# A change to a kernel

A Trainium2 kernel in raw Bass. Each change is traced through the code before it is run; then its result is given, and at the end why.

## The inputs

From the reference program:

~~~python
D_MODEL = 1024
BATCH = 1
SEQ = 1024
DEPTH = 1
DEC_BATCH = 1
DEC_SEQ = 32
PAST_LEN = 512
CHUNK = 64
LEFT_CHUNKS = 8
D_MIX = D_MODEL
D_ATTN = D_MIX // 2
D_POOL = D_MIX - D_ATTN
HEAD_DIM = 64
N_HEADS = D_ATTN // HEAD_DIM
ATTN_SCALE = HEAD_DIM ** -0.5
REL_CLIP = 128
N_REL = 2 * REL_CLIP + 1
POOL_WINDOWS = (2, 4, 8, 16)
N_POOL_GROUPS = len(POOL_WINDOWS)
POOL_GROUP_DIM = D_POOL // N_POOL_GROUPS
POOL_HIST = max(POOL_WINDOWS) - 1
D_IN = 3 * D_ATTN + D_POOL
D_FF = 4 * D_MODEL
D_PLE = 256
EPS = 1e-6
NEG_INF = -1e30
kernel_name = "hybrid_chunk_band_attn_pool_streaming_step"
_drawn_inputs = setup_inputs
def setup_inputs(seed: int = 0) -> dict:
    key = jax.random.key(seed)
    ks = jax.random.split(key, 32)
    f32 = jnp.float32
    kv_win = min(LEFT_CHUNKS * CHUNK, PAST_LEN)
    def nrm(k, shape, scale):
        return scale * jax.random.normal(k, shape, f32)
    def gain(k, n):
        return 1.0 + 0.05 * jax.random.normal(k, (DEPTH, n), f32)
    return {
        "x_prompt": nrm(ks[0], (BATCH, SEQ, D_MODEL), 1.0),
        "x_sample": nrm(ks[1], (DEC_BATCH, DEC_SEQ, D_MODEL), 1.0),
        "cache_k": nrm(ks[2], (DEPTH, DEC_BATCH, kv_win, N_HEADS, HEAD_DIM), 1.0),
        "cache_v": nrm(ks[3], (DEPTH, DEC_BATCH, kv_win, N_HEADS, HEAD_DIM), 1.0),
        "state_pool": nrm(ks[4], (DEPTH, DEC_BATCH, POOL_HIST, D_POOL), 1.0),
        "p_prompt": nrm(ks[5], (DEPTH, BATCH, SEQ, D_PLE), 1.0),
        "p_sample": nrm(ks[6], (DEPTH, DEC_BATCH, DEC_SEQ, D_PLE), 1.0),
        "g_mix_pre": gain(ks[7], D_MODEL),
        "g_mix_post": gain(ks[8], D_MODEL),
        "g_ff_pre": gain(ks[9], D_MODEL),
        "g_ff_post": gain(ks[10], D_MODEL),
        "g_ple_post": gain(ks[11], D_MODEL),
        "w_in": nrm(ks[12], (DEPTH, D_MODEL, D_IN), D_MODEL ** -0.5),
        "rel_bias": nrm(ks[13], (DEPTH, N_HEADS, N_REL), 0.1),
        "w_pool": nrm(ks[14], (DEPTH, N_POOL_GROUPS, POOL_GROUP_DIM, POOL_GROUP_DIM), POOL_GROUP_DIM ** -0.5),
        "pool_scale": 1.0 + 0.1 * jax.random.normal(ks[15], (DEPTH, D_POOL), f32),
        "w_out": nrm(ks[16], (DEPTH, D_MIX, D_MODEL), D_MIX ** -0.5),
        "w_ff1": nrm(ks[17], (DEPTH, D_MODEL, D_FF), D_MODEL ** -0.5),
        "w_ff2": nrm(ks[18], (DEPTH, D_FF, D_MODEL), D_FF ** -0.5),
        "w_ple": nrm(ks[19], (DEPTH, D_PLE, D_MODEL), D_PLE ** -0.5),
        "w_ple_gate": nrm(ks[20], (DEPTH, D_MODEL, D_MODEL), D_MODEL ** -0.5),
    }
def setup_inputs(seed=0):
    import zlib
    import numpy as np
    out = dict(_drawn_inputs(seed))
    spreads = {}
    factors = {'rel_bias': 7.813}
    for name, (base, spread) in spreads.items():
        noise = np.random.default_rng([zlib.crc32(name.encode()), seed]).standard_normal(out[name].shape)
        drawn = base * np.exp(spread * noise) if base else spread * noise
        out[name] = __import__('jax').numpy.asarray(drawn.astype(out[name].dtype))
    for name, factor in factors.items():
        out[name] = (out[name] * factor).astype(out[name].dtype)
    return out
~~~

## The kernel

This version passes the check below. Parts that the changes do not touch are left out, as marked.

~~~python
from contextlib import ExitStack
import concourse.bass as bass
from concourse import mybir
F32 = mybir.dt.float32
F32R = mybir.dt.float32r
ALU = mybir.AluOpType
ACT = mybir.ActivationFunctionType
P = 128
D_MODEL = 1024
KT = D_MODEL // P
SEQ, DEC = 1024, 32
TOK = SEQ + DEC
NB, BW = 3, TOK // 3
CHUNK, LEFT = 64, 512
N_HEADS, HEAD = 8, 64
PAIRS = N_HEADS // 2
WIN = LEFT + 2 * CHUNK
CACHE = 512
SKEYS = CACHE + DEC
EXT = WIN + P - 1
# ... lines 21 to 23 left out
UCOLS = HIST + SEQ + HIST + DEC
FF_CHUNKS = 4
EPS = 1e-6
NEG = -1e30
QSCALE = HEAD ** -0.5
ABLK = ((0, 384), (384, 384), (768, 288))
# ... lines 30 to 35 stand in the diff
D_GATE = D_FF + 2 * KT * FF_CHUNKS
D_END = D_GATE + KT
W_OF_D = 3 * PAIRS
R_OF_D = 4 * PAIRS
N_RAW = D_END + R_OF_D
GAIN_ROWS = PAIRS + (D_END - D_OUT) // 2
def n_tiles(u):
    return min(u + 1, 5) if u < SAMPLE_UNIT else 5
def unit_no(j, u):
# ... lines 45 to 55 stand in the diff
          y_t, k_new, v_new, pool_p, pool_s):
    bias_rows = nc.dram_tensor("bias_rows", (N_HEADS, P, WIN), F32, kind="Internal").ap()
    TILE = TOK * 4
    ACTS = KT * TILE
    base = 16512
    def at(name, shape, off, dt=F32):
# ... lines 62 to 71 left out
    mh = at("mh", [KT, TOK], o_mh, F32R)
    ml = at("ml", [KT, TOK], o_ml, F32R)
# ... lines 74 to 81 left out
    tb = at("tb", [4, 384], o_tb)
# ... lines 83 to 85 left out
    ident = at("ident", [P], o_const + 512)
# ... lines 87 to 91 left out
    row_sum = at("row_sum", [2], o_const + 2912)
    inv_sum = at("inv_sum", [2], o_const + 2944)
    q_h = [at(f"q_h{h}", [2, 384], o_mh + h * 3072, F32R) for h in range(2)]
    q_l = [at(f"q_l{h}", [2, 384], o_mh + (2 + h) * 3072, F32R) for h in range(2)]
    kk = [at(f"kk{h}", [TOK], o_mh + 12288 + h * TILE, F32R) for h in range(2)]
# ... lines 97 to 100 left out
    pt_h = at("pt_h", [5, 256], o_y, F32R)
    pt_l = at("pt_l", [5, 256], o_y + 5120, F32R)
    prob = at("prob", [2, WIN], o_y + 10240)
# ... lines 104 to 106 left out
    kc = [at(f"kc{h}", [CACHE], o_y + 24576 + h * 2048, F32R) for h in range(2)]
    wh3 = at("wh3", [KT, P], o_ss, F32R)
    wl3 = at("wl3", [KT, P], o_y + 28672, F32R)
# ... lines 110 to 119 left out
    p_raw = at("p_raw", [2, TOK], o_ml)
    xsum2 = at("xsum2", [KT, TOK], o_ml)
    with ExitStack() as ctx:
        ps = ctx.enter_context(nc.psum_tensor("ps", [P, 8, 512], F32))
        flat = ps[:, :, :].rearrange("p a b -> p (a b)")
        def dense_ps(s):
            return ps[:, NB * s:NB * s + NB, 0:BW]
        def blocks(t):
# ... lines 128 to 136 stand in the diff
        raw_in = [sem("raw_in0"), sem("raw_in1")]
        vecs_in, pool_w_in, state_in, gains_in = sem("vecs_in"), sem("pool_w_in"), sem("state_in"), sem("gains_in")
        rows_in, corners_in, bias_in, bias_s_in = sem("rows_in"), sem("corners_in"), sem("bias_in"), sem("bias_s_in")
        p_in, wp_in = sem("p_in"), sem("wp_in")
        k_out, v_out, u_out, y_out = sem("k_out"), sem("v_out"), sem("u_out"), sem("y_out")
        const_made = sem("const_made")
        w_gained, w_high, w_low = sem("w_gained"), sem("w_high"), sem("w_low")
        x_high, x_low, x_sq = sem("x_high"), sem("x_low"), sem("x_sq")
        stat_mm, stat_var, stat_root, stat_inv = sem("stat_mm"), sem("stat_var"), sem("stat_root"), sem("stat_inv")
        tile_mm, tile_out = sem("tile_mm"), sem("tile_out")
# ... lines 147 to 153 stand in the diff
        scaled, added, xsum_put = sem("scaled"), sem("added"), sem("xsum_put")
        sq_done, hid_high, hid_low = sem("sq_done"), sem("hid_high"), sem("hid_low")
        p_high, p_low, wp_high, wp_low = sem("p_high"), sem("p_low"), sem("wp_high"), sem("wp_low")
        ple_mm, gate_put, gated, zeroed, carried = sem("ple_mm"), sem("gate_put"), sem("gated"), sem("zeroed"), sem("carried")
        block = ctx.enter_context(nc.Block())
        def apart(eng):
            eng.sem_inc(carried, 1)
# ... lines 161 to 178 left out
        def _(sp):
# ... lines 180 to 200 left out
            rows = bias_rows.rearrange("h p c -> p h c")
# ... lines 202 to 231 left out
        def _(pe):
# ... lines 233 to 236 left out
            def dense_k(s, k, a_hi, a_lo):
                for b in range(NB):
                    mm = split3(ps[:, NB * s + b, 0:BW], wh[s][:, k, :], wl[s][:, k, :],
                                a_hi[:, k, b * BW:(b + 1) * BW], a_lo[:, k, b * BW:(b + 1) * BW],
                                k == 0, k == KT - 1)
                return mm
            def weights_ready(r):
                pe.wait_ge(w_high, r + 1)
                pe.wait_ge(w_low, r + 1)
            def dense_tile(d, s, a_hi, a_lo):
                weights_ready(d + R_OF_D)
                pe.wait_ge(tile_out, d - 1)
                for k in range(KT):
                    mm = dense_k(s, k, a_hi, a_lo)
                mm.then_inc(tile_mm, 1)
            def first_tile(r, d_free, stage, stats):
# ... lines 253 to 255 left out
                for k in range(KT):
                    pe.wait_ge(x_high, KT * stage + k + 1)
                    pe.wait_ge(x_low, KT * stage + k + 1)
                    mm = dense_k(0, k, xh, xl)
                    if k == KT - 1:
                        mm.then_inc(tile_mm, 1)
                    if stats:
                        pe.wait_ge(x_sq, KT * stage + k + 1)
                        for b in range(NB):
                            mm = pe.matmul(ps[:, NB + b, 0:BW], ones[:, :], xsq[:, k, b * BW:(b + 1) * BW],
                                           start=(k == 0), stop=(k == KT - 1))
                        if k == KT - 1:
                            mm.then_inc(stat_mm, 1)
            def out_stats(n):
                pe.wait_ge(sq_sum, KT * n + 1)
                for b in range(NB):
                    mm = pe.matmul(ps[:, b, 0:BW], ones[:, :], ss[:, b * BW:(b + 1) * BW], start=True, stop=True)
                mm.then_inc(stat_mm, 1)
            pe.wait_ge(const_made, 4)
            first_tile(0, 0, 0, True)
            def u_tile(g):
# ... lines 277 to 281 left out
                for k in range(KT):
                    mm = dense_k(g % 2, k, xh, xl)
                mm.then_inc(tile_mm, 1)
            def pool_tile(g):
# ... lines 286 to 288 left out
                for b in range(NB):
                    mm = pe.matmul(ps[:, NB * (g % 2) + b, 0:BW], pool_w[:, g, :], diff[:, b * BW:(b + 1) * BW],
                                   start=True, stop=True)
                mm.then_inc(pool_mm, 1)
# ... lines 293 to 299 left out
            def proj(j, c, half):
                t, (tok, n) = c % 3, ABLK[c // 3]
                out = ps[:, c % 2, 0:n]
                if half == 0:
                    if c < 3:
# ... lines 305 to 311 stand in the diff
                for k in range(4 * half, 4 * half + 4):
                    mm = split3(out, a_wh[t][:, k, :], a_wl[t][:, k, :], xh[:, k, tok:tok + n], xl[:, k, tok:tok + n],
                                k == 0, k == KT - 1)
                if half:
                    mm.then_inc(blk_mm, 1)
            def turn_v(j, c):
                tok, n = ABLK[c // 3]
                pe.wait_ge(blk_t, block_no(j, c))
                for i in range(0, n, P):
                    m = min(P, n - i)
                    mm = pe.transpose(ps[0:m, c % 2, i:i + P], tb[:, 1, i:i + m], ident[:, :])
                mm.then_inc(v_turn, 1)
# ... lines 324 to 389 stand in the diff
                    elif i < 4:
                        vh, vl = vc_h[:, i, :], vc_l[:, i, :]
                    else:
                        rows = DEC
                        vh, vl = v_h[0:DEC, 8, :], v_l[0:DEC, 8, :]
                    mm = split3(pv_ps[:, 0:cols], vh, vl, pt_h[0:rows, i, 0:cols], pt_l[0:rows, i, 0:cols],
                                i == 0, i == n - 1)
                mm.then_inc(pv_mm, 1)
            def slot(j, c, unit, prev):
                if c is not None:
                    if isinstance(j, int) and j == 0 and c == 0:
# ... lines 401 to 413 left out
            def out_tile(d, s, first):
                weights_ready(d + R_OF_D)
                pe.wait_ge(tile_out, d - 1)
                for k in range(KT):
                    if first:
                        pe.wait_ge(mix_high, k + 1)
                        pe.wait_ge(mix_low, k + 1)
                    mm = dense_k(s, k, mh, ml)
                mm.then_inc(tile_mm, 1)
# ... lines 423 to 429 stand in the diff
                for s in range(2):
                    dense_tile(2 * i + (D_OUT + s), s, mh, ml)
            pe.wait_ge(tile_out, D_FF - 1)
            out_stats(1)
            pe.wait_ge(tile_out, D_FF)
            pe.wait_ge(stat_var, 2)
            first_tile(D_FF + R_OF_D, 0, 1, True)
            pe.wait_ge(stat_var, 3)
            dense_tile(D_FF + 1, 1, xh, xl)
            with pe.Fori(1, KT // 2) as i:
# ... lines 440 to 448 stand in the diff
                with pe.Fori(0, KT // 2) as i:
                    for s in range(2):
                        dense_tile(2 * KT * c + 2 * i + (D_FF + s), s, xh, xl)
                second(c)
            pe.wait_ge(tile_out, D_GATE - 1)
            out_stats(2)
            def ple_tile(m, s, first=False):
# ... lines 456 to 459 left out
                else:
                    weights_ready(d + R_OF_D)
                    pe.wait_ge(gate_put, m)
                    for k in range(KT):
                        for b in range(NB):
                            mm = split3(ps[:, b, 0:BW], wh[s][:, k, :], wl[s][:, k, :],
                                        xh[:, k, b * BW:(b + 1) * BW], xl[:, k, b * BW:(b + 1) * BW],
                                        k == 0, k == KT - 1)
                    mm.then_inc(tile_mm, 1)
                if first:
                    pe.wait_ge(tile_out, D_GATE)
# ... lines 471 to 474 left out
                for k in range(2):
                    for b in range(NB):
                        mm = split3(ps[:, NB + b, 0:BW], wp_h[s][:, k, :], wp_l[s][:, k, :],
                                    p_h[:, k, b * BW:(b + 1) * BW], p_l[:, k, b * BW:(b + 1) * BW],
                                    k == 0, k == 1)
                mm.then_inc(ple_mm, 1)
# ... lines 481 to 488 left out
        def _(act):
            def act_copy(out, in_):
                return act.activation(out, in_, ACT.Copy)
            def split_high(w, r, s, hi):
                act.wait_ge(w_gained, w + 1)
                act_copy(hi[:, :, :], w_raw[s][:, :, :]).then_inc(w_high, 1)
            def ahead(d, s):
                act.wait_ge(tile_mm, d + 1)
# ... lines 497 to 503 left out
            def x_parts(stage, k, squares):
                act_copy(xh[:, k, :], y[:, k, :]).then_inc(x_high, 1)
# ... lines 506 to 516 left out
            for g in range(GROUPS):
                act.wait_ge(tile_mm, g + 1)
                split_high(g + 2, g + 2, g % 2, wh[g % 2])
                act.wait_ge(tile_out, g + 1)
                act.dma_start(pool_p[g], u_ext[:, SEQ:SEQ + HIST]).then_inc(u_out, 16)
# ... lines 522 to 524 left out
                if g == GROUPS - 1:
                    split_high(W_U + 2, W_U + 2, 0, wh3)
                if g >= 1:
                    act.wait_ge(pool_mm, g)
                    act.activation(mix[:, GROUPS + g - 1, :].rearrange("p (a b) -> p a b", a=NB), dense_ps((g - 1) % 2),
                                   ACT.Identity, scale=vec[:, 3, g - 1:g]).then_inc(pool_put, 1)
            act.wait_ge(pool_mm, GROUPS)
            act.activation(mix[:, 2 * GROUPS - 1, :].rearrange("p (a b) -> p a b", a=NB), dense_ps(1),
                           ACT.Identity, scale=vec[:, 3, GROUPS - 1:GROUPS]).then_inc(pool_put, 1)
# ... lines 534 to 540 stand in the diff
                        o0 = 0 if b == 1 else 256
                        act.dma_start(v_new[bass.ds(j, 1), :, o0:o0 + n - n0].rearrange("a p c -> (a p) c"),
# ... lines 543 to 563 stand in the diff
                if b < 2:
                    act_copy(v_h[:, 3 * b:3 * b + 3, :],
                             ps[:, c % 2, 0:384].rearrange("p (t d) -> p t d", d=P)).then_inc(blk_high, 1)
                else:
# ... lines 568 to 582 stand in the diff
                    for h in range(2):
                        act.wait_ge(s_max, head_no(j, u, h))
                        act.activation(prob[:, h, lo:WIN], prob[:, h, lo:WIN], ACT.Exp, scale=-1.0,
                                       bias=neg_max[:, h:h + 1], accum_out=row_sum[:, h:h + 1]).then_inc(s_exp, 1)
                else:
                    act.wait_ge(s_max, head_no(j, u, 0))
                    act.activation(prob[0:64, 0, 0:SKEYS], prob[0:64, 0, 0:SKEYS], ACT.Exp, scale=-1.0,
                                   bias=neg_max[0:64, 0:1], accum_out=row_sum[0:64, 0:1]).then_inc(s_exp, 1)
            def put_mix(j, u):
                act.wait_ge(pv_mm, unit_no(j, u))
                tok, n = P * u, (P if u < SAMPLE_UNIT else DEC)
# ... lines 594 to 597 left out
            def split_cache(j):
                r = 4 * j + W_U + 3
                act.wait_ge(raw_in[1], 16 * (2 * j + 4))
                if not isinstance(j, int) or j > 0:
                    act.wait_ge(pv_mm, UNITS * j)
                raw = w_raw[1][:, :, :].rearrange("p k n -> p (k n)")
                for h in range(2):
                    rr = slice(64 * h, 64 * h + 64)
                    act_copy(kc[h][rr, :], raw[rr, 0:CACHE])
                act_copy(vc_h[:, :, :], raw[:, CACHE:2 * CACHE].rearrange("p (t d) -> p t d", d=P)).then_inc(w_high, 1)
# ... lines 608 to 617 stand in the diff
                if prev:
                    turned_high(*prev)
                if c is not None and c % 3 == 2:
                    v_high(j, c - 1)
                if unit:
# ... lines 623 to 629 stand in the diff
                        act.wait_ge(blk_mm, block_no(j, 6))
                        split_high(3 * j + W_U + 3, 0, 0, wh[0])
                    if c == 8:
                        act.wait_ge(blk_mm, block_no(j, 7))
                        split_high(3 * j + W_U + 4, 0, 1, wh[1])
            act.wait_ge(corners_in, 16 * 2 * N_HEADS)
            attention(act, slot)
            act.wait_ge(mix_put, UNITS * PAIRS)
            act.wait_ge(pool_put, GROUPS)
            act.wait_ge(k_out, 32 * PAIRS)
            act.wait_ge(v_out, 32 * PAIRS)
            for k in range(KT):
                act_copy(mh[:, k, :], mix[:, k, :]).then_inc(mix_high, 1)
            def out_step(d, s):
# ... lines 644 to 647 left out
                act.activation(blocks(tmp[:, :]), dense_ps(s), ACT.Square).then_inc(tile_out, 1)
# ... lines 649 to 658 left out
            def hidden_step(d, s, n, m):
                ahead(d, s)
                act.wait_ge(tile_out, d + 1)
                act.activation(tmp[:, :], tmp[:, :], ACT.Square).then_inc(sq_done, 1)
                act.wait_ge(sq_done, n + 1)
                act_copy(mh[:, bass.ds(m, 1), :].rearrange("p a t -> p (a t)"), tmp[:, :]).then_inc(hid_high, 1)
            def ff_chunk(c, last):
# ... lines 666 to 668 left out
                with act.Fori(0, KT // 2) as i:
                    for s in range(2):
                        d = 2 * KT * c + 2 * i + (D_FF + KT + s)
                        ahead(d, s)
                        if last:
                            m = 2 * i + s
                            act.wait_ge(tile_out, d + 1)
# ... lines 676 to 713 left out
        def _(dve):
            def sub(out, a, b):
                return dve.tensor_tensor(out, a, b, ALU.subtract)
            def split_low(r, s, hi, lo):
                dve.wait_ge(w_high, r + 1)
                sub(lo[:, :, :], w_raw[s][:, :, :], hi[:, :, :]).then_inc(w_low, 1)
# ... lines 720 to 745 left out
            for g, w in enumerate(POOL_WINDOWS):
                dve.wait_ge(tile_mm, g + 1)
# ... lines 748 to 755 left out
                dve.tensor_copy(u_ext[:, S0:S0 + HIST], state[:, g, :]).then_inc(tile_out, 1)
# ... lines 757 to 759 left out
                dve.wait_ge(tile_out, g + 1)
# ... lines 761 to 771 left out
                for o0, c0, n in ((0, HIST, SEQ), (SEQ, S0 + HIST, DEC)):
                    last = dve.scalar_tensor_tensor(out=diff[:, o0:o0 + n], in0=a[:, c0:c0 + n], scalar=1.0 / w,
                                                    in1=u_ext[:, c0:c0 + n], op0=ALU.mult, op1=ALU.subtract)
# ... lines 775 to 777 left out
                dve.tensor_tensor(diff[:, 0:w - 1], a[:, HIST:HIST + w - 1], inv_n[:, 0:w - 1], ALU.mult)\
                    .then_inc(u_run, 1)
                runs += 1
                dve.wait_ge(u_run, runs)
                sub(diff[:, 0:w - 1], diff[:, 0:w - 1], u_ext[:, HIST:HIST + w - 1]).then_inc(u_diff, 1)
            def block_t(j, c):
# ... lines 784 to 791 stand in the diff
                        dve.wait_ge(stores, 32 * j)
                    dve.tensor_tensor(tb[:, t, 0:n], ps[:, c % 2, 0:n], rb[:, tok:tok + n], ALU.mult).then_inc(blk_t, 1)
                else:
                    dve.scalar_tensor_tensor(out=tb[:, t, 0:n], in0=ps[:, c % 2, 0:n], scalar=QSCALE,
                                             in1=rb[:, tok:tok + n], op0=ALU.mult, op1=ALU.mult).then_inc(blk_t, 1)
            def block_low(j, c):
# ... lines 798 to 815 stand in the diff
                dve.wait_ge(blk_high, high_no(j, c, 0))
                if b < 2:
                    sub(v_l[:, 3 * b:3 * b + 3, :], ps[:, c % 2, 0:384].rearrange("p (t d) -> p t d", d=P),
                        v_h[:, 3 * b:3 * b + 3, :]).then_inc(blk_low, 1)
                else:
# ... lines 821 to 864 stand in the diff
                for h in range(2):
                    r, o = slice(64 * h, 64 * h + 64), slice(64 - 64 * h, 128 - 64 * h)
                    sub(kc[h][o, :], raw[r, 0:CACHE], kc[h][r, :])
                sub(vc_l[:, :, :], raw[:, CACHE:2 * CACHE].rearrange("p (t d) -> p t d", d=P), vc_h[:, :, :])\
                    .then_inc(w_low, 1)
            def slot(j, c, unit, prev):
# ... lines 871 to 881 stand in the diff
                    block_low(j - 1, 8)
                if prev:
                    turned_low(*prev)
                if c is not None and c % 3 == 2:
                    v_low(j, c - 1)
# ... lines 887 to 893 stand in the diff
                        split_low(4 * j + W_U + 4, 0, wh[0], wl[0])
                    if c == 8:
                        split_low(4 * j + W_U + 5, 1, wh[1], wl[1])
            attention(dve, slot)
            for k in range(KT):
                dve.wait_ge(mix_high, k + 1)
                sub(ml[:, k, :], mix[:, k, :], mh[:, k, :]).then_inc(mix_low, 1)
            with dve.Fori(0, KT // 2) as i:
                for s in range(2):
                    ahead(2 * i + (D_OUT + s), s)
            def new_x(stage, n, g):
                variance(n, ss, dense_ps(0))
                inverse(n, ss)
                for k in range(KT + 2):
                    if k < KT:
                        dve.scalar_tensor_tensor(out=y[:, k, :], in0=y[:, k, :], scalar=vec[:, g, k:k + 1],
                                                 in1=ss[:, :], op0=ALU.mult, op1=ALU.mult).then_inc(scaled, 1)
                    if k >= 2 and stage < 3:
                        dve.wait_ge(x_high, KT * stage + k - 1)
                        sub(xl[:, k - 2, :], y[:, k - 2, :], xh[:, k - 2, :]).then_inc(x_low, 1)
# ... lines 914 to 916 left out
            def hidden_step(d, s, n, m):
                dve.wait_ge(tile_mm, d + 1)
                if not (isinstance(n, int) and n == 0):
                    dve.wait_ge(hid_low, n)
                    dve.wait_ge(hid_high, n)
                dve.scalar_tensor_tensor(out=blocks(tmp[:, :]), in0=dense_ps(s), scalar=0.0, in1=blocks(rb[:, :]),
                                         op0=ALU.max, op1=ALU.mult).then_inc(tile_out, 1)
                ahead(d, s)
                dve.wait_ge(hid_high, n + 1)
                sub(ml[:, bass.ds(m, 1), :].rearrange("p a t -> p (a t)"), tmp[:, :],
                    mh[:, bass.ds(m, 1), :].rearrange("p a t -> p (a t)")).then_inc(hid_low, 1)
            def ff_chunk(c, peel=False):
# ... lines 929 to 934 left out
                with dve.Fori(0, KT // 2) as i:
                    for s in range(2):
# ... lines 937 to 941 left out
                        else:
                            dve.wait_ge(tile_out, d - KT)
                            dve.tensor_tensor(ym, ym, dense_ps(s), ALU.add).then_inc(tile_out, 1)
# ... lines 945 to 953 left out
            sub(p_l[:, :, :], p_raw[:, :, :], p_h[:, :, :]).then_inc(p_low, 1)
            wp_part(0, 0)
            wp_part(1, 1)
            def gate_step(m, s, more):
# ... lines 958 to 961 left out
                dve.tensor_tensor(blocks(y[:, bass.ds(m, 1), :].rearrange("p a t -> p (a t)")), dense_ps(1),
                                  blocks(tmp[:, :]), ALU.mult).then_inc(gated, 1)
# ... lines 964 to 972 left out
        def _(pool):
            pool.memset(ones[:, :], 1.0).then_inc(const_made, 1)
            pool.memset(ident[:, :], 0.0).then_inc(const_made, 1)
            pool.memset(neg[:, :], NEG).then_inc(const_made, 1)
            pool.wait_ge(const_made, 2)
            pool.affine_select(out=ident[:, :], in_=ident[:, :], compare_op=ALU.not_equal, fill=1.0, base=0,
# ... lines 979 to 981 left out
            def gain_tile(arrived, s, row):
                pool.wait_ge(raw_in[s], 16 * arrived)
                apart(pool)
                g = gain[:, bass.ds(row, 1), :].rearrange("p a k -> p (a k)").unsqueeze(2).to_broadcast([P, KT, P])
                pool.tensor_tensor(w_raw[s][:, :, :], w_raw[s][:, :, :], g, ALU.mult).then_inc(w_gained, 1)
            for w in range(W_U + 3):
# ... lines 988 to 1007 stand in the diff
                        pool.tensor_copy(q_s[:, part, h, DEC * h:DEC * h + DEC], q[h][:, 0, 256:256 + DEC])\
                            .then_inc(qs_put, 1)
            def slot(j, c, unit, prev):
                if unit:
# ... lines 1012 to 1014 left out
                if c is not None and c >= 6:
# ... lines 1016 to 1024 left out
            pool.wait_ge(blk_mm, BLOCKS * PAIRS)
# ... lines 1026 to 1028 left out
            with pool.Fori(0, KT // 2) as i:
                for s in range(2):
# ... lines 1031 to 1033 left out
                    pool.wait_ge(tile_out, m + D_OUT + 1)
                    sum_squares(m)
            def new_x(stage, parts):
                pool.wait_ge(xsum_put, KT * stage)
                for k in range(KT):
                    pool.wait_ge(scaled, KT * (stage - 1) + k + 1)
                    pool.tensor_tensor(y[:, k, :], y[:, k, :], parts[:, k, :], ALU.add).then_inc(added, 1)
# ... lines 1041 to 1045 left out
            pool.wait_ge(tile_mm, D_GATE - KT)
# ... lines 1047 to 1067 left out
def kernel(**inputs):
# ... lines 1069 to 1073 left out
    def feature_major(prompt, sample):
        return np.concatenate([prompt, sample], 0).T.reshape(-1, P, TOK)
    def tiles(w):
        k, m = w.shape
        return w.reshape(k // P, P, m // P, P).transpose(2, 1, 0, 3).reshape(m // P, P, -1)
    w_in = tiles(a["w_in"][0])
    q, k, v, u = (w_in[4 * i:4 * i + 4] for i in range(4))
# ... lines 1081 to 1087 stand in the diff
    stream.append(tiles(a["w_ple_gate"][0]))
    w_stream = np.concatenate(stream, 0)
    def columns(g):
        return g.reshape(-1, P).T
    none = np.full((P, KT), one)
    rows = [columns(a["g_mix_pre"][0])] * PAIRS + [none] * 4
    rows += ([columns(a["g_ff_pre"][0])] * 4 + [none] * 4) * FF_CHUNKS + [none] * 4
    gains = np.stack(rows, 1)
# ... lines 1096 to 1124 left out
~~~

## The check

Each version is built for the chip and then run in the instruction-level simulator with its race detector on. The run must end, and the outputs must be finite and agree with the reference within bounds. A version can fail by a data race, a semaphore race, a deadlock, NaN or inf, wrong values, a read of memory that it has not written, or a refusal by the build. The simulator fills memory that was never written with NaN and refuses most reads of bytes that still belong to an earlier tile.

## Change 1, to the kernel above

~~~diff
--- before.py
+++ after.py
@@ -30,6 +30,7 @@
 SAMPLE_UNIT = SEQ // P
 UNITS = SAMPLE_UNIT + 1
 BLOCKS = 9
+Q, V, K = 0, 1, 2
 W_U = GROUPS
 D_OUT = 4
 D_FF = D_OUT + KT
@@ -45,11 +46,13 @@
     return UNITS * j + u + 1
 def head_no(j, u, h):
     return (2 * UNITS - 1) * j + 2 * u + h + 1
-def turned_no(j, u, part):
-    return 14 * j + (u if u <= 4 else 4 + 2 * (u - 4)) + part + 1
+def turned_no(j, u):
+    return 15 * j + (u + 1 if u < 3 else 3 + 2 * (u - 2))
+def second_no(j, u):
+    return SAMPLE_UNIT * j + min(u, SAMPLE_UNIT - 1) + 1
 def block_no(j, c):
     return BLOCKS * j + c + 1
-HIGH_COPIES = (2, 1, 4)
+HIGH_COPIES = (4, 1, 2)
 def high_no(j, c, n):
     return 21 * j + 7 * (c // 3) + sum(HIGH_COPIES[:c % 3]) + n + 1
 def build(nc, x_t, p_t, w_stream, w_ple, gains, vecs, w_pool, state_t, bias_ext,
@@ -128,9 +131,11 @@
             return t.rearrange("p (a b) -> p a b", a=NB)
         def score_cols(h):
             return 2 * 512 + (128 if h == 0 else 768)
-        turned = flat[:, 5 * 512:7 * 512]
-        turned4 = flat[:, 7 * 512 + 256:8 * 512]
-        pv_ps = flat[:, 7 * 512:7 * 512 + 256]
+        SAMPLE_COL = 2 * 512
+        pv_ps = flat[:, 5 * 512:5 * 512 + 256]
+        turned = flat[:, 5 * 512 + 256:8 * 512].rearrange("p (t c) -> p t c", c=256)
+        def parts(n):
+            return ((0, min(n, 3)),) if n <= 3 else ((0, 3), (3, n))
         def sem(name):
             return ctx.enter_context(nc.semaphore(name))
         x_in = [sem(f"x_in{k}") for k in range(KT)]
@@ -147,7 +152,9 @@
         u_run, u_diff, pool_mm, pool_put = sem("u_run"), sem("u_diff"), sem("pool_mm"), sem("pool_put")
         blk_mm, blk_t, blk_high, blk_low, v_turn = sem("blk_mm"), sem("blk_t"), sem("blk_high"), sem("blk_low"), sem("v_turn")
         qs_zero, qs_put = sem("qs_zero"), sem("qs_put")
-        s_mm, s_max, s_exp, s_inv, s_norm = sem("s_mm"), sem("s_max"), sem("s_exp"), sem("s_inv"), sem("s_norm")
+        s_mm, s_max, s_exp = sem("s_mm"), sem("s_max"), sem("s_exp")
+        s_inv = [sem("s_inv0"), sem("s_inv1")]
+        s_norm = [sem("s_norm0"), sem("s_norm1")]
         t_mm, t_high, t_low, pv_mm, mix_put = sem("t_mm"), sem("t_high"), sem("t_low"), sem("pv_mm"), sem("mix_put")
         mix_high, mix_low = sem("mix_high"), sem("mix_low")
         sq_put, sq_sum = sem("sq_put"), sem("sq_sum")
@@ -305,7 +312,7 @@
                         weights_ready(4 * j + W_U + t)
                     if not isinstance(j, int) or j > 0 or c >= 2:
                         before = c - 2 if c else -1
-                        if before % 3 == 1:
+                        if before % 3 == V:
                             pe.wait_ge(blk_low, block_no(j, before if c > 1 else -2))
                         else:
                             pe.wait_ge(blk_t, block_no(j, before if c > 1 else -1 - c))
@@ -324,66 +331,67 @@
             def scores(j, u):
                 if u < SAMPLE_UNIT:
                     b, n = u // 3, n_tiles(u)
-                    pe.wait_ge(blk_low, block_no(j, 3 * b + 2))
-                    pe.wait_ge(blk_high, high_no(j, 3 * b + 2, 3))
+                    pe.wait_ge(blk_low, block_no(j, 3 * b + K))
+                    pe.wait_ge(blk_high, high_no(j, 3 * b + K, 1))
                     if isinstance(j, int) and j == 0 and u == 0:
                         pe.wait_ge(pool_put, GROUPS)
                     else:
                         pe.wait_ge(s_max, head_no(j, u - 1, 1))
                     lo = WIN - P * n
                     q0 = P * u - ABLK[b][0]
-                    for h in range(2):
-                        cut = 384 if h == 0 else 256
-                        for a, e in ((lo, cut), (max(lo, cut), WIN)):
-                            if e <= a:
-                                continue
+                    cuts = ((0, max(lo, 384), WIN), (1, lo, 256), (0, lo, 384), (1, max(lo, 256), WIN))
+                    for i, (h, a, e) in enumerate(cuts):
+                        if e > a:
                             out = flat[:, score_cols(h) + a:score_cols(h) + e]
                             key0 = P * (u + 1) - WIN + a
                             keys = kk[h][:, key0:key0 + e - a]
                             pe.matmul(out, q_h[h][:, b % 2, q0:q0 + P], keys, start=True, stop=False)
                             mm = pe.matmul(out, q_l[h][:, b % 2, q0:q0 + P], keys, start=False, stop=True)
+                        if i >= 2:
+                            mm.then_inc(s_mm, 1)
                 else:
                     pe.wait_ge(qs_put, 4 * j + 4)
                     pe.wait_ge(s_max, head_no(j, u - 1, 1))
                     pe.wait_ge(w_low, 4 * j + W_U + 4)
-                    for a, e in ((0, 384), (384, CACHE), (CACHE, SKEYS)):
-                        out = flat[0:64, score_cols(0) + a:score_cols(0) + e]
+                    for a, e in ((0, CACHE), (CACHE, SKEYS)):
+                        out = flat[0:64, SAMPLE_COL + a:SAMPLE_COL + e]
                         for i in range(4):
                             h = i // 2
-                            keys = kc[h][:, a:e] if a < CACHE else kk[h][:, SEQ:TOK]
+                            keys = kc[h][:, :] if a < CACHE else kk[h][:, SEQ:TOK]
                             mm = pe.matmul(out, q_s[:, i % 2, h, :], keys, start=(i == 0), stop=(i == 3))
-                mm.then_inc(s_mm, 1)
+                    mm.then_inc(s_mm, 1)
             def turn(j, u):
                 n = n_tiles(u)
                 whole = u < SAMPLE_UNIT
-                pe.wait_ge(s_norm, head_no(j, u, 1 if whole else 0))
+                pe.wait_ge(s_norm[0], unit_no(j, u))
                 if u > 0 or not isinstance(j, int) or j > 0:
-                    pe.wait_ge(t_low, turned_no(j, u - 1, 1 if n_tiles(u - 1) == 5 else 0) if u > 0
-                               else turned_no(j - 1, 8, 1))
+                    pe.wait_ge(t_low, turned_no(j, u - 1) if u > 0 else turned_no(j - 1, 8))
                     pe.wait_ge(mix_put, unit_no(j, u - 1))
                 if not whole:
                     apart(pe)
-                for i in range(n):
+                for i0, i1 in parts(n):
                     if whole:
-                        c0 = WIN - P * n + P * i
                         for h in range(2):
-                            out = (turned[:, 256 * i + P * h:256 * i + P * h + P] if i < 4
-                                   else turned4[:, P * h:P * h + P])
-                            mm = pe.transpose(out, prob[:, h, c0:c0 + P], ident[:, :])
-                    elif i < 4:
-                        mm = pe.transpose(turned[:, 256 * i:256 * i + 64], prob[0:64, 0, P * i:P * i + P],
-                                          ident[0:64, 0:64])
+                            if h == 1 and i0 == 0:
+                                pe.wait_ge(s_norm[1], second_no(j, u))
+                            for i in range(i0, i1):
+                                c0 = WIN - P * n + P * i
+                                mm = pe.transpose(turned[:, i, P * h:P * h + P], prob[:, h, c0:c0 + P], ident[:, :])
                     else:
-                        mm = pe.transpose(turned4[0:DEC, 0:64], prob[0:64, 0, CACHE:SKEYS], ident[0:64, 0:64])
-                mm.then_inc(t_mm, 1)
+                        for i in range(i0, i1):
+                            m = P if i < 4 else DEC
+                            mm = pe.transpose(turned[0:m, i, 0:64], prob[0:64, 0, P * i:P * i + m], ident[0:64, 0:64])
+                    mm.then_inc(t_mm, 1)
             def weigh_values(j, u):
                 n = n_tiles(u)
-                pe.wait_ge(t_low, turned_no(j, u, 1 if n == 5 else 0))
+                pe.wait_ge(t_low, turned_no(j, u) - (len(parts(n)) - 1))
                 whole = u < SAMPLE_UNIT
-                pe.wait_ge(blk_low, block_no(j, 3 * (u // 3 if whole else 2) + 1))
-                cols = 256 if whole else 64
+                pe.wait_ge(blk_low, block_no(j, 3 * (u // 3 if whole else 2) + V))
+                cols = 256
                 for i in range(n):
                     rows = P
+                    if i == 3:
+                        pe.wait_ge(t_low, turned_no(j, u))
                     if whole:
                         t = u + 1 - n + i
                         vh, vl = v_h[:, t, :], v_l[:, t, :]
@@ -423,7 +431,7 @@
             pe.wait_ge(blk_low, block_no(PAIRS - 1, BLOCKS - 1))
             pe.wait_ge(pool_put, GROUPS)
             pe.wait_ge(s_max, head_no(PAIRS - 1, 8, 0))
-            pe.wait_ge(t_low, turned_no(PAIRS - 1, 8, 1))
+            pe.wait_ge(t_low, turned_no(PAIRS - 1, 8))
             out_tile(D_OUT, 0, True)
             out_tile(D_OUT + 1, 1, False)
             with pe.Fori(1, KT // 2) as i:
@@ -440,9 +448,17 @@
                 for s in range(2):
                     dense_tile(2 * i + (D_FF + s), s, xh, xl)
             def second(c):
-                with pe.Fori(0, KT // 2) as i:
+                d = 2 * KT * c + (D_FF + KT)
+                weights_ready(d + R_OF_D)
+                pe.wait_ge(tile_out, d - 1)
+                for k in range(KT):
+                    if k >= KT - 2:
+                        pe.wait_ge(hid_low, KT * c + k + 1)
+                    mm = dense_k(0, k, mh, ml)
+                mm.then_inc(tile_mm, 1)
+                dense_tile(d + 1, 1, mh, ml)
+                with pe.Fori(1, KT // 2) as i:
                     for s in range(2):
-                        pe.wait_ge(hid_low, KT * c + KT)
                         dense_tile(2 * KT * c + 2 * i + (D_FF + KT + s), s, mh, ml)
             second(0)
             with pe.Fori(1, FF_CHUNKS) as c:
@@ -534,7 +550,7 @@
             def block_high(j, c):
                 t, b = c % 3, c // 3
                 tok, n = ABLK[b]
-                if t == 1:
+                if t == V:
                     if b:
                         act.wait_ge(blk_t, block_no(j, c))
                         n0 = 128 if b == 1 else 0
@@ -543,21 +559,21 @@
                                       tb[:, 1, n0:n]).then_inc(v_out, 16)
                     return
                 act.wait_ge(blk_t, block_no(j, c))
-                if t == 0:
+                if t == K:
+                    for h in range(2):
+                        r = slice(64 * h, 64 * h + 64)
+                        act_copy(kk[h][r, tok:tok + n], tb[r, K, 0:n]).then_inc(blk_high, 1)
                     if b:
                         n0 = 128 if b == 1 else 0
                         o0 = 0 if b == 1 else 256
                         act.dma_start(k_new[bass.ds(j, 1), :, o0:o0 + n - n0].rearrange("a p c -> (a p) c"),
-                                      tb[:, 0, n0:n]).then_inc(k_out, 16)
-                    for h in range(2):
-                        r = slice(64 * h, 64 * h + 64)
-                        act_copy(kk[h][r, tok:tok + n], tb[r, 0, 0:n]).then_inc(blk_high, 1)
+                                      tb[:, K, n0:n]).then_inc(k_out, 16)
                 else:
                     for dup in range(2):
                         for h in range(2):
                             r = slice(64 * h, 64 * h + 64)
                             o = r if dup == 0 else slice(64 - 64 * h, 128 - 64 * h)
-                            act_copy(q_h[h][o, b % 2, 0:n], tb[r, 2, 0:n]).then_inc(blk_high, 1)
+                            act_copy(q_h[h][o, b % 2, 0:n], tb[r, Q, 0:n]).then_inc(blk_high, 1)
             def v_high(j, c):
                 b = c // 3
                 act.wait_ge(v_turn, 3 * j + b + 1)
@@ -568,15 +584,11 @@
                     act_copy(v_h[:, 6:8, :], ps[:, c % 2, 0:256].rearrange("p (t d) -> p t d", d=P))
                     act_copy(v_h[0:DEC, 8, :], ps[0:DEC, c % 2, 256:384]).then_inc(blk_high, 1)
             def turned_high(j, u):
-                n = n_tiles(u)
-                act.wait_ge(t_mm, unit_no(j, u))
                 cols = 256 if u < SAMPLE_UNIT else 64
-                m = min(n, 4)
-                act_copy(pt_h[:, 0:m, 0:cols], turned.rearrange("p (t c) -> p t c", c=256)[:, 0:m, 0:cols])\
-                    .then_inc(t_high, 1)
-                if n == 5:
-                    rows = P if u < SAMPLE_UNIT else DEC
-                    act_copy(pt_h[0:rows, 4, 0:cols], turned4[0:rows, 0:cols]).then_inc(t_high, 1)
+                p = parts(n_tiles(u))
+                for n, (i0, i1) in enumerate(p):
+                    act.wait_ge(t_mm, turned_no(j, u) - (len(p) - 1 - n))
+                    act_copy(pt_h[:, i0:i1, 0:cols], turned[:, i0:i1, 0:cols]).then_inc(t_high, 1)
             def exps(j, u):
                 if u < SAMPLE_UNIT:
                     lo = WIN - P * n_tiles(u)
@@ -608,10 +620,8 @@
             def slot(j, c, unit, prev):
                 if c is not None:
                     if c == 0 and not (isinstance(j, int) and j == 0):
-                        act.wait_ge(blk_mm, block_no(j - 1, 8))
-                        split_high(3 * j + W_U + 2, 0, 0, wh3)
                         block_high(j - 1, 8)
-                    if c > 0:
+                    if c > 0 and (c - 1) % 3 != Q:
                         block_high(j, c - 1)
                 elif unit and unit[1] == 6:
                     block_high(j - 1, 8)
@@ -623,7 +633,12 @@
                     exps(*unit)
                 if prev:
                     put_mix(*prev)
+                if c is not None and c % 3 == 1:
+                    block_high(j, c - 1)
                 if c is not None:
+                    if c == 0 and not (isinstance(j, int) and j == 0):
+                        act.wait_ge(blk_mm, block_no(j - 1, 8))
+                        split_high(3 * j + W_U + 2, 0, 0, wh3)
                     if c == 4:
                         split_cache(j)
                     if c == 7:
@@ -784,8 +799,8 @@
                 t, b = c % 3, c // 3
                 tok, n = ABLK[b]
                 dve.wait_ge(blk_mm, block_no(j, c))
-                stores = k_out if t == 0 else v_out
-                if t < 2:
+                stores = k_out if t == K else v_out
+                if t != Q:
                     if b == 2:
                         dve.wait_ge(stores, 32 * j + 16)
                     elif b == 0 and not (isinstance(j, int) and j == 0):
@@ -798,18 +813,18 @@
                 t, b = c % 3, c // 3
                 tok, n = ABLK[b]
                 dve.wait_ge(blk_t, block_no(j, c))
-                if t == 0:
+                if t == K:
                     for h in range(2):
                         r, o = slice(64 * h, 64 * h + 64), slice(64 - 64 * h, 128 - 64 * h)
                         dve.wait_ge(blk_high, high_no(j, c, h))
-                        i = sub(kk[h][o, tok:tok + n], tb[r, 0, 0:n], kk[h][r, tok:tok + n])
+                        i = sub(kk[h][o, tok:tok + n], tb[r, K, 0:n], kk[h][r, tok:tok + n])
                     i.then_inc(blk_low, 1)
                 else:
                     for h in range(2):
                         r = slice(64 * h, 64 * h + 64)
                         dve.wait_ge(blk_high, high_no(j, c, h))
                         for o in (slice(0, 64), slice(64, 128)):
-                            i = sub(q_l[h][o, b % 2, 0:n], tb[r, 2, 0:n], q_h[h][r, b % 2, 0:n])
+                            i = sub(q_l[h][o, b % 2, 0:n], tb[r, Q, 0:n], q_h[h][r, b % 2, 0:n])
                     i.then_inc(blk_low, 1)
             def v_low(j, c):
                 b = c // 3
@@ -821,44 +836,46 @@
                     sub(v_l[:, 6:8, :], ps[:, c % 2, 0:256].rearrange("p (t d) -> p t d", d=P), v_h[:, 6:8, :])
                     sub(v_l[0:DEC, 8, :], ps[0:DEC, c % 2, 256:384], v_h[0:DEC, 8, :]).then_inc(blk_low, 1)
             def turned_low(j, u):
-                n = n_tiles(u)
                 cols = 256 if u < SAMPLE_UNIT else 64
-                m = min(n, 4)
-                dve.wait_ge(t_high, turned_no(j, u, 0))
-                sub(pt_l[:, 0:m, 0:cols], turned.rearrange("p (t c) -> p t c", c=256)[:, 0:m, 0:cols],
-                    pt_h[:, 0:m, 0:cols]).then_inc(t_low, 1)
-                if n == 5:
-                    rows = P if u < SAMPLE_UNIT else DEC
-                    dve.wait_ge(t_high, turned_no(j, u, 1))
-                    sub(pt_l[0:rows, 4, 0:cols], turned4[0:rows, 0:cols], pt_h[0:rows, 4, 0:cols]).then_inc(t_low, 1)
+                p = parts(n_tiles(u))
+                for n, (i0, i1) in enumerate(p):
+                    dve.wait_ge(t_high, turned_no(j, u) - (len(p) - 1 - n))
+                    sub(pt_l[:, i0:i1, 0:cols], turned[:, i0:i1, 0:cols], pt_h[:, i0:i1, 0:cols]).then_inc(t_low, 1)
             def maxima(j, u):
-                dve.wait_ge(s_mm, unit_no(j, u))
+                dve.wait_ge(s_mm, head_no(j, u, 0))
                 if u == 0:
                     dve.wait_ge(bias_in, 16 * j + 16)
                 if u == SAMPLE_UNIT:
                     dve.wait_ge(bias_s_in, 32 * j + 32)
                 if not (isinstance(j, int) and j == 0 and u == 0):
-                    dve.wait_ge(t_mm, unit_no(j, u - 1))
+                    dve.wait_ge(t_mm, turned_no(j, u - 1) if u > 0 else turned_no(j - 1, 8))
                 apart(dve)
                 if u < SAMPLE_UNIT:
                     lo = WIN - P * n_tiles(u)
                     for h in range(2):
+                        if h == 1:
+                            dve.wait_ge(s_mm, head_no(j, u, 1))
+                            apart(dve)
                         c0 = score_cols(h)
                         dve.tensor_tensor_reduce(out=prob[:, h, lo:WIN], in0=flat[:, c0 + lo:c0 + WIN],
                                                  in1=bias[:, h, lo:WIN], scale=-1.0, scalar=3.0e38, op0=ALU.add,
                                                  op1=ALU.min, accum_out=neg_max[:, h:h + 1]).then_inc(s_max, 1)
                 else:
-                    c0 = score_cols(0)
-                    dve.tensor_tensor_reduce(out=prob[0:64, 0, 0:SKEYS], in0=flat[0:64, c0:c0 + SKEYS],
+                    dve.tensor_tensor_reduce(out=prob[0:64, 0, 0:SKEYS],
+                                             in0=flat[0:64, SAMPLE_COL:SAMPLE_COL + SKEYS],
                                              in1=bias_s[0:64, :], scale=-1.0, scalar=3.0e38, op0=ALU.add,
                                              op1=ALU.min, accum_out=neg_max[0:64, 0:1]).then_inc(s_max, 1)
             def inverses(j, u):
+                rows = P if u < SAMPLE_UNIT else 64
+                dve.wait_ge(s_exp, head_no(j, u, 0))
+                dve.reciprocal(inv_sum[0:rows, 0:1], row_sum[0:rows, 0:1]).then_inc(s_inv[0], 1)
                 if u < SAMPLE_UNIT:
                     dve.wait_ge(s_exp, head_no(j, u, 1))
-                    dve.reciprocal(inv_sum[:, :], row_sum[:, :]).then_inc(s_inv, 1)
-                else:
-                    dve.wait_ge(s_exp, head_no(j, u, 0))
-                    dve.reciprocal(inv_sum[0:64, 0:1], row_sum[0:64, 0:1]).then_inc(s_inv, 1)
+                    dve.reciprocal(inv_sum[:, 1:2], row_sum[:, 1:2]).then_inc(s_inv[1], 1)
+                    dve.wait_ge(s_inv[1], second_no(j, u))
+                    apart(dve)
+                    pr = prob[:, 1, WIN - P * n_tiles(u):WIN]
+                    dve.tensor_scalar(pr, pr, inv_sum[:, 1:2], 1.0, ALU.mult, ALU.mult).then_inc(s_norm[1], 1)
             def split_cache(j):
                 dve.wait_ge(w_high, 4 * j + W_U + 4)
                 raw = w_raw[1][:, :, :].rearrange("p k n -> p (k n)")
@@ -871,11 +888,10 @@
                 if c is not None:
                     if c == 0 and not (isinstance(j, int) and j == 0):
                         block_t(j - 1, 8)
-                        split_low(4 * j + W_U + 2, 0, wh3, wl3)
                         block_low(j - 1, 8)
                     if c > 0:
                         block_t(j, c - 1)
-                        if (c - 1) % 3 != 1:
+                        if (c - 1) % 3 == K:
                             block_low(j, c - 1)
                 elif unit and unit[1] == 6:
                     block_t(j - 1, 8)
@@ -887,7 +903,11 @@
                 if unit:
                     maxima(*unit)
                     inverses(*unit)
+                if c is not None and (c - 1) % 3 == Q:
+                    block_low(j, c - 1)
                 if c is not None:
+                    if c == 0 and not (isinstance(j, int) and j == 0):
+                        split_low(4 * j + W_U + 2, 0, wh3, wl3)
                     if c == 4:
                         split_cache(j)
                     if c == 7:
@@ -988,20 +1008,19 @@
                 gain_tile(w // 2 + 1, w % 2, 0)
             def scale_rows(j, u):
                 whole = u < SAMPLE_UNIT
-                pool.wait_ge(s_inv, unit_no(j, u))
+                pool.wait_ge(s_inv[0], unit_no(j, u))
                 apart(pool)
                 lo = WIN - P * n_tiles(u)
-                for h in range(2 if whole else 1):
-                    pr = prob[:, h, lo:WIN] if whole else prob[0:64, 0, 0:SKEYS]
-                    iv = inv_sum[:, h:h + 1] if whole else inv_sum[0:64, 0:1]
-                    pool.tensor_scalar(pr, pr, iv, 1.0, ALU.mult, ALU.mult).then_inc(s_norm, 1)
+                pr = prob[:, 0, lo:WIN] if whole else prob[0:64, 0, 0:SKEYS]
+                iv = inv_sum[:, 0:1] if whole else inv_sum[0:64, 0:1]
+                pool.tensor_scalar(pr, pr, iv, 1.0, ALU.mult, ALU.mult).then_inc(s_norm[0], 1)
             def place_queries(j):
-                pool.wait_ge(blk_low, block_no(j, 8))
-                pool.wait_ge(blk_high, high_no(j, 8, 3))
+                pool.wait_ge(blk_low, block_no(j, 6 + Q))
+                pool.wait_ge(blk_high, high_no(j, 6 + Q, 3))
                 if isinstance(j, int) and j == 0:
                     pool.wait_ge(qs_zero, 1)
                 else:
-                    pool.wait_ge(s_mm, unit_no(j - 1, 8))
+                    pool.wait_ge(s_mm, head_no(j - 1, 8, 0))
                 apart(pool)
                 for part, q in enumerate((q_h, q_l)):
                     for h in range(2):
@@ -1081,7 +1100,7 @@
     cache_k = a["cache_k"][0, 0].transpose(1, 2, 0).reshape(PAIRS, P, CACHE)
     cache_v = a["cache_v"][0, 0].reshape(4, P, PAIRS, P).transpose(2, 1, 0, 3).reshape(PAIRS, P, CACHE)
     cache = np.concatenate([cache_k, cache_v], 2)
-    stream = [u] + [t[j:j + 1] for j in range(PAIRS) for t in (k, v, q, cache)] + [tiles(a["w_out"][0])]
+    stream = [u] + [t[j:j + 1] for j in range(PAIRS) for t in (q, v, k, cache)] + [tiles(a["w_out"][0])]
     ff1, ff2 = tiles(a["w_ff1"][0]), a["w_ff2"][0]
     for c in range(FF_CHUNKS):
         stream += [ff1[KT * c:KT * c + KT], tiles(ff2[D_MODEL * c:D_MODEL * c + D_MODEL])]
~~~

### Trace

1. Hunks in order.
- Constants: `Q, V, K = 0, 1, 2`; `turned_no` counts 15 per pair; `second_no` is new; `HIGH_COPIES` becomes (4, 1, 2).
- PSUM: `pv_ps` moves to bank 5, low half. `turned` takes bank 5's high half, bank 6 and bank 7. Sample scores start at bank 2, column 0.
- Semaphores: `s_inv` and `s_norm` become pairs.
- PE: projection wait named V; `scores` reordered with two `s_mm` increments; `turn` in parts; `weigh_values` waits in parts and uses 256 columns; `second(c)` peels a tile with finer `hid_low` waits.
- ACT: K and Q roles swapped, K store after its copies, Q copies and the `wh3` split later in the slot, `turned_high` in parts.
- DVE: the same roles; `maxima` per head; `inverses` also scales head 1; Q low and the `wh3` split later.
- Pool: scales head 0 only; `place_queries` waits on block 6.
- Host: stream order q, v, k, cache.

2. Score regions. Head 0 is 1152..1791 (banks 2, 3); head 1 is 1792..2431 (banks 3, 4). The `cuts` order is head 0 in bank 3, head 1 in bank 3, head 0 in bank 2, head 1 in bank 4. At u=4, lo=0, all four run. At u=0, lo=512: i=1 and i=2 are empty, so i=2 increments on the matmul of i=0, and i=3 makes a fresh one. At u=2, lo=256, i=1 is empty. Does PE touch bank 2 or 3 after head 0's increment? Only i=3 remains, starting at 2048 or later, bank 4. DVE reads head 0 in banks 2 and 3 meanwhile, and the Trainium skill's PSUM page makes different banks safe. Each product's start and stop pair closes before the next start, so cleared bits harm nothing.

3. `s_mm` counts: 8·2+1 = 17 per pair, which is `2 * UNITS - 1`. The sample waits on 17j+17, its only increment. The next u=0 waits for `s_max` at `head_no(j, -1, 1)` = 17j. Sample outputs are 512 columns in bank 2 and 32 in bank 3, each within one bank. Counts agree.

4. Turned counts: u=0..8 give 1, 2, 3, 5, 7, 9, 11, 13, 15. Parts are 1, 1, 1, then 2 each, total 15. `turned_no - (len(p) - 1 - n)` at u=3 gives 4, then 5. `turned_no(j - 1, 8)` = 15j. Consistent on PE, ACT and DVE.

5. Does PE write bank 5 for values while it is still being read? Part 0 is tiles 0..2, banks 5 and 6; part 1 is bank 7. `weigh_values` first waits for `t_low` of part 0, after both readers finish there, and only bank 7 may still be read. Tile 3 is gated by `if i == 3`. The next `turn` waits for all of `t_low` and for `mix_put`, so `pv_ps` has been drained too. That also orders `pt_h` overwrites behind the previous values product.

6. Sample columns: PE now reads `pt_h[0:rows, i, 0:256]`, but only 64 columns are rewritten. Columns 64..255 were filled by unit 7 for all five tiles, hence written and ordered. Copies of tile 4 read all 128 rows though the transpose writes 32; the other rows hold unit 7's transposes. These are finite bytes; the line of `put_mix` that selects output columns is left out and untouched.

7. Head 1 scaling on DVE: `dve.wait_ge(s_exp, head_no(j, u, 1))` covers `prob`, and the wait on `s_inv[1]` covers the reciprocal just written, the same-engine hazard the Trainium skill's VectorE page warns about. Its threshold 8j+u+1 matches eight increments per pair. `turn` waits for `s_norm[0]`, then `s_norm[1]` before h=1. The next `maxima` waits for `t_mm`, so `prob` and `inv_sum` are free by then.

8. `blk_high` order for a block triple: Q four copies at the end of slot 1, V one in slot 2, K two in slot 3, matching (4, 1, 2). `blk_low` is Q, V, K as well. `tb[:, Q]` is rewritten only at slot 4, after DVE has waited for V's and K's high copies, hence Q's fourth copy. K stores in blocks 5 and 8 give `k_out` 32 per pair; `block_t` waits for 32j+16 and 32j, which protects `tb[:, K]`.

9. Does the earlier Q overwrite live queries? Block 0 of pair j+1 goes to `q_h[h][:, 0]`, which units 6 and 7 of pair j read. The tail test `unit[1] == 6` suggests units 6, 7, 8 occupy slots 0, 1, 2. Q copies in slot 1 follow `exps` of unit 7, whose `s_max` wait implies its scores ended. DVE's low half follows `maxima` of unit 7. Those score readers are ordered.

10. A third reader is `place_queries(j)`, reading `q[h][:, 0, 256:288]` on Pool. Formerly the overwrite was in slot 3, behind unit 8's scores and `pe.wait_ge(qs_put, 4 * j + 4)`. In slot 1 that is not available. If Pool issues it before scaling unit 6, the chain `s_norm[0]` of 6, `t_mm` of 6, `maxima` of 7, `exps` of 7 orders it. If it is issued later, nothing printed orders it and the overwrite would be a data race. The call is in the left-out lines 1012 to 1014, so this stays open.

11. Do sample scores still wait for the new keys in `kk[h][:, SEQ:TOK]`? `qs_put` now implies only block 6, but PE waited for `block_no(j, 3 * b + K)` = block 8 before unit 6. K's copy into columns 0..383 for j+1 comes in slot 3, past the sample in slot 2. Closed on both sides.

12. The `wh3` split moves after units in both ACT and DVE at c=0. PE needs it at c=2. `put_mix(prev)` before it waits for `pv_mm`, whose inputs `t_high` and `t_low` are made earlier in the slot; no cycle appears. The `w_high` order of cache, c=7, c=8, c=0 is kept. `a_wh[t]` follows the stream order; QSCALE follows the else of `if t != Q`.

13. `second(c)`: for k<6 there is no `hid_low` wait. `tile_out` at d-1 means hidden tile 6 was evacuated, and that DVE instruction was behind `dve.wait_ge(hid_low, n)` with n=8c+6. So k=0..5 are ready; k=6 waits for 8c+7 and k=7 for 8c+8. Later tiles follow in PE order.

14. Handover to the output product: `out_tile(D_OUT + 1, 1)` writes banks 3 to 5, now containing `pv_ps`. The first output tile waits for `mix_high`, which ACT makes after `act.wait_ge(mix_put, UNITS * PAIRS)`. The bank is drained.

15. Weighing: counts, banks and semaphores close everywhere printed. The riskiest new access is the slot-1 write of `q_h[h][o, 0, 0:n]`. For unit 7 it is closed by `act.wait_ge(s_max, head_no(j, u, h))`; for `place_queries` the deciding line is left out. The forecast is a pass, with a data race there as the main alternative.

Verdict before the run: it passes the check (chance of passing: 62 in 100).

### Result

The version passed the check.

## Why change 1 passed

A near version failed with a data race:

~~~text
PsumBankConflict: PSUM bank conflict (core 0): DVE READ(ps) and the earlier PE WRITE(ps) both use PSUM bank 3, partitions 0-31, and nothing orders them: the earlier instruction is PE instruction #527 and engine DVE is only synchronized with PE instructions through #525.
Prior Instruction I-884 :  PE Matmult out=[dt.float32@ps_set+1920:[[4096, 128], [1, 128]]] in=[dt.float32r@kk1_82_set:[[1056, 128], [1, 128]], dt.float32r@q_l1_80_set+384:[[768, 128], [1, 128]]] start_tensor_calc=False stop_tensor_calc=True tile_size=(128, 128) tile_position=(0, 0) 
[cut]
~~~

From that version to this one:

~~~diff
--- before.py
+++ after.py
@@ -340,9 +340,7 @@
                     lo = WIN - P * n
                     q0 = P * u - ABLK[b][0]
-                    for h in range(2):
-                        cut = 384 if h == 0 else 256
-                        for a, e in ((lo, cut), (max(lo, cut), WIN)):
-                            if e <= a:
-                                continue
+                    cuts = ((0, max(lo, 384), WIN), (1, lo, 256), (0, lo, 384), (1, max(lo, 256), WIN))
+                    for i, (h, a, e) in enumerate(cuts):
+                        if e > a:
                             out = flat[:, score_cols(h) + a:score_cols(h) + e]
                             key0 = P * (u + 1) - WIN + a
@@ -350,5 +348,6 @@
                             pe.matmul(out, q_h[h][:, b % 2, q0:q0 + P], keys, start=True, stop=False)
                             mm = pe.matmul(out, q_l[h][:, b % 2, q0:q0 + P], keys, start=False, stop=True)
-                        mm.then_inc(s_mm, 1)
+                        if i >= 2:
+                            mm.then_inc(s_mm, 1)
                 else:
                     pe.wait_ge(qs_put, 4 * j + 4)
~~~

The easiest place to break was the early release of head 0. `maxima` now starts after `dve.wait_ge(s_mm, head_no(j, u, 0))`, while PE is still computing head 1. Head 0 occupies columns 1152 to 1791 of `flat` and head 1 occupies 1792 to 2431, so they share bank 3.

The near version looped `for h in range(2)` and incremented `s_mm` at each head's end. DVE could then read head 0 in bank 3 while PE wrote head 1's `(lo, cut)` piece there. The message shows that write: `ps_set+1920`, 128 columns, with `q_l1_80_set+384`. This matches unit 3, where lo is 128 and `b % 2` is 1. DVE is synchronized only through #525, while the write is #527.

The new `cuts` tuple computes both heads' bank 3 pieces first, then head 0 in bank 2, then head 1 in bank 4. With `if i >= 2:`, the first increment follows all bank 3 writes and only bank 4 remains. For units 0 and 1 the piece at i=2 is empty, so the increment goes on the last earlier matmul.

The deciding rule is on the PSUM page and in the message: two engines must not use one bank and quadrant unordered, even at disjoint columns. On the chip this version was not run.

The trace in hindsight. Step 2 decided it: it placed the heads in banks 2, 3 and 4, ran `cuts`, and found only bank 4 left after head 0's increment. The near run confirms that this was the live risk, though step 15 ranked the `q_h` overwrite higher.

Step 10 left the `place_queries` overwrite open because the call is not printed; the pass shows no race reported there in the simulator and settles nothing about the chip. Step 9 inferred the unit-to-slot map from `unit[1] == 6`. Step 13 relied on the value passed as `n`, and step 12 on `a_wh`, neither of them printed.

To carry over. To carry over: when one completion increment is split so that a reader starts on part of a PSUM result, list the banks of every later write up to the writer's wait for the reader (here on `s_max`), and check that none is in a bank and quadrant the reader uses, even at other columns.
